# Turning the attention query and key blocks through the vector engine's block transpose and the DRAM scratch, in place of tensor-engine transposes, during the QKV projection

A Trainium2 kernel in raw Bass, reviewed for correctness before it was run.

## The reference

~~~python
import math
import jax, jax.numpy as jnp
from jax import lax
import numpy as np
D_MODEL = 2048
BATCH = 1
SEQ = 256
DEPTH = 1
HEAD_DIM = 128
A_Q_HEADS = 8
A_KV_HEADS = 2
A_WINDOW = 128
A_BLOCK = 128
B_HEADS = 8
GRID_W = 64
B_WIN_R = 8
B_WIN_C = 16
B_QBLK_R = 8
B_QBLK_C = 16
D_FF = 5632
MACARON_W = 0.5
RMS_EPS = 1e-6
NEG_INF = -1e30
A_Q_W = A_Q_HEADS * HEAD_DIM
A_KV_W = A_KV_HEADS * HEAD_DIM
B_W = B_HEADS * HEAD_DIM
IN_PROJ_W = A_Q_W + 2 * A_KV_W + 3 * B_W + 2 * D_MODEL
kernel_name = "hybrid_window_gqa_natten2d_macaron"
def rms_norm(x, g):
    xf = x.astype(jnp.float32)
    y = xf * lax.rsqrt(jnp.mean(xf * xf, axis=-1, keepdims=True) + RMS_EPS)
    return (y * g.astype(jnp.float32)).astype(x.dtype)
def swiglu_ffn(x, w_in, w_out):
    g, u = jnp.split(x @ w_in, 2, axis=-1)
    return (jax.nn.silu(g) * u) @ w_out
def alibi_slopes(n_heads):
    return np.array([2.0 ** (-8.0 * (i + 1) / n_heads) for i in range(n_heads)], dtype=np.float32)
def windowed_gqa(q, k, v, sink):
    b, s, hq, d = q.shape
    hkv = k.shape[2]
    grp = hq // hkv
    nb = s // A_BLOCK
    nshift = 1 + 2 * (A_WINDOW // A_BLOCK)
    span = nshift * A_BLOCK
    pad = ((0, 0), (A_WINDOW, A_WINDOW), (0, 0), (0, 0))
    kp = jnp.pad(k, pad)
    vp = jnp.pad(v, pad)
    kb = jnp.concatenate([kp[:, j * A_BLOCK: j * A_BLOCK + s].reshape(b, nb, A_BLOCK, hkv, d)
                          for j in range(nshift)], axis=2)
    vb = jnp.concatenate([vp[:, j * A_BLOCK: j * A_BLOCK + s].reshape(b, nb, A_BLOCK, hkv, d)
                          for j in range(nshift)], axis=2)
    qb = q.reshape(b, nb, A_BLOCK, hkv, grp, d)
    scores = jnp.einsum('bnqkgd,bnskd->bnkgqs', qb, kb).astype(jnp.float32) * (d ** -0.5)
    a = np.arange(A_BLOCK)[:, None]
    jj = np.arange(span)[None, :]
    absd = np.abs(a + A_WINDOW - jj).astype(np.float32)
    key_pos = np.arange(nb)[:, None, None] * A_BLOCK - A_WINDOW + jj[None]
    valid = (absd[None] <= A_WINDOW) & (key_pos >= 0) & (key_pos < s)
    slopes = alibi_slopes(hq).reshape(hkv, grp, 1, 1)
    bias = jnp.asarray(-slopes * absd[None, None])
    logits = jnp.where(jnp.asarray(valid)[None, :, None, None], scores + bias[None, None], NEG_INF)
    sink_l = jnp.broadcast_to(sink.astype(jnp.float32).reshape(1, 1, hkv, grp, 1, 1),
                              logits.shape[:-1] + (1,))
    p = jax.nn.softmax(jnp.concatenate([logits, sink_l], axis=-1), axis=-1)[..., :-1]
    out = jnp.einsum('bnkgqs,bnskd->bnqkgd', p.astype(v.dtype), vb)
    return out.reshape(b, s, hq * d)
def neighbourhood_attention_2d(q, k, v, rpb):
    b, s, h, d = q.shape
    rows = s // GRID_W
    kr = min(B_WIN_R, rows)
    kc = min(B_WIN_C, GRID_W)
    qr = math.gcd(rows, B_QBLK_R)
    qc = math.gcd(GRID_W, B_QBLK_C)
    lr = min(qr + kr - 1, rows)
    lc = min(qc + kc - 1, GRID_W)
    nrb = rows // qr
    ncb = GRID_W // qc
    rs = np.clip(np.arange(rows) - kr // 2, 0, rows - kr)
    cs = np.clip(np.arange(GRID_W) - kc // 2, 0, GRID_W - kc)
    key_rows = np.minimum(rs[::qr], rows - lr)[:, None] + np.arange(lr)
    key_cols = np.minimum(cs[::qc], GRID_W - lc)[:, None] + np.arange(lc)
    q_rows = np.arange(nrb)[:, None] * qr + np.arange(qr)
    q_cols = np.arange(ncb)[:, None] * qc + np.arange(qc)
    dr = key_rows[:, None, :] - q_rows[:, :, None]
    dc = key_cols[:, None, :] - q_cols[:, :, None]
    rstart = rs[q_rows][:, :, None]
    cstart = cs[q_cols][:, :, None]
    vr = (key_rows[:, None, :] >= rstart) & (key_rows[:, None, :] < rstart + kr)
    vc = (key_cols[:, None, :] >= cstart) & (key_cols[:, None, :] < cstart + kc)
    full = (nrb, ncb, qr, qc, lr, lc)
    valid = (vr[:, None, :, None, :, None] & vc[None, :, None, :, None, :]).reshape(nrb, ncb, qr * qc, lr * lc)
    ridx = np.broadcast_to(np.clip(dr + B_WIN_R - 1, 0, 2 * B_WIN_R - 2)[:, None, :, None, :, None], full)
    cidx = np.broadcast_to(np.clip(dc + B_WIN_C - 1, 0, 2 * B_WIN_C - 2)[None, :, None, :, None, :], full)
    ridx = ridx.reshape(nrb, ncb, qr * qc, lr * lc)
    cidx = cidx.reshape(nrb, ncb, qr * qc, lr * lc)
    bias = rpb.astype(jnp.float32)[:, ridx, cidx].transpose(1, 2, 0, 3, 4)
    def gather_blocks(t):
        t5 = t.reshape(b, rows, GRID_W, h, d)
        tr = jnp.take(t5, key_rows.reshape(-1), axis=1).reshape(b, nrb, lr, GRID_W, h, d)
        tb = jnp.take(tr, key_cols.reshape(-1), axis=3).reshape(b, nrb, lr, ncb, lc, h, d)
        return tb.transpose(0, 1, 3, 2, 4, 5, 6).reshape(b, nrb, ncb, lr * lc, h, d)
    qg = q.reshape(b, nrb, qr, ncb, qc, h, d).transpose(0, 1, 3, 2, 4, 5, 6).reshape(b, nrb, ncb, qr * qc, h, d)
    kg = gather_blocks(k)
    vg = gather_blocks(v)
    scores = jnp.einsum('bijqhd,bijkhd->bijhqk', qg, kg).astype(jnp.float32) * (d ** -0.5)
    logits = jnp.where(jnp.asarray(valid)[None, :, :, None], scores + bias[None], NEG_INF)
    p = jax.nn.softmax(logits, axis=-1)
    out = jnp.einsum('bijhqk,bijkhd->bijqhd', p.astype(v.dtype), vg)
    out = out.reshape(b, nrb, ncb, qr, qc, h * d).transpose(0, 1, 3, 2, 4, 5)
    return out.reshape(b, s, h * d)
def hybrid_mixer(u, w_in, b_gate, sink_a, rpb_b, w_up_a, w_up_b, w_out):
    b, s, _ = u.shape
    cuts = np.cumsum([A_Q_W, A_KV_W, A_KV_W, B_W, B_W, B_W, D_MODEL]).tolist()
    qa, ka, va, qb, kb, vb, ga, gb = jnp.split(u @ w_in, cuts, axis=-1)
    bga, bgb = jnp.split(b_gate, 2)
    ya = windowed_gqa(qa.reshape(b, s, A_Q_HEADS, HEAD_DIM),
                      ka.reshape(b, s, A_KV_HEADS, HEAD_DIM),
                      va.reshape(b, s, A_KV_HEADS, HEAD_DIM), sink_a) @ w_up_a
    yb = neighbourhood_attention_2d(qb.reshape(b, s, B_HEADS, HEAD_DIM),
                                    kb.reshape(b, s, B_HEADS, HEAD_DIM),
                                    vb.reshape(b, s, B_HEADS, HEAD_DIM), rpb_b) @ w_up_b
    m = jax.nn.sigmoid(ga + bga) * ya + jax.nn.sigmoid(gb + bgb) * yb
    return m @ w_out
def setup_inputs(seed: int = 0) -> dict:
    key = jax.random.key(seed)
    ks = jax.random.split(key, 20)
    f32 = jnp.float32
    def w(k, shape, fan_in):
        return jax.random.normal(k, shape, f32) * (fan_in ** -0.5)
    def gain(k):
        return 1.0 + 0.05 * jax.random.normal(k, (DEPTH, D_MODEL), f32)
    return {
        "x": jax.random.normal(ks[0], (BATCH, SEQ, D_MODEL), f32),
        "ffn1_pre_g": gain(ks[1]),
        "ffn1_w_in": w(ks[2], (DEPTH, D_MODEL, 2 * D_FF), D_MODEL),
        "ffn1_w_out": w(ks[3], (DEPTH, D_FF, D_MODEL), D_FF),
        "ffn1_post_g": gain(ks[4]),
        "mix_pre_g": gain(ks[5]),
        "w_in": w(ks[6], (DEPTH, D_MODEL, IN_PROJ_W), D_MODEL),
        "b_gate": 0.01 * jax.random.normal(ks[7], (DEPTH, 2 * D_MODEL), f32),
        "sink_a": jax.random.normal(ks[8], (DEPTH, A_Q_HEADS), f32),
        "rpb_b": 0.02 * jax.random.normal(ks[9], (DEPTH, B_HEADS, 2 * B_WIN_R - 1, 2 * B_WIN_C - 1), f32),
        "w_up_a": w(ks[10], (DEPTH, A_Q_W, D_MODEL), A_Q_W),
        "w_up_b": w(ks[11], (DEPTH, B_W, D_MODEL), B_W),
        "w_out": w(ks[12], (DEPTH, D_MODEL, D_MODEL), D_MODEL),
        "mix_post_g": gain(ks[13]),
        "ffn2_pre_g": gain(ks[14]),
        "ffn2_w_in": w(ks[15], (DEPTH, D_MODEL, 2 * D_FF), D_MODEL),
        "ffn2_w_out": w(ks[16], (DEPTH, D_FF, D_MODEL), D_FF),
        "ffn2_post_g": gain(ks[17]),
    }
def reference(x, ffn1_pre_g, ffn1_w_in, ffn1_w_out, ffn1_post_g, mix_pre_g, w_in, b_gate, sink_a,
              rpb_b, w_up_a, w_up_b, w_out, mix_post_g, ffn2_pre_g, ffn2_w_in, ffn2_w_out, ffn2_post_g):
    h = x
    for l in range(DEPTH):
        f1 = swiglu_ffn(rms_norm(h, ffn1_pre_g[l]), ffn1_w_in[l], ffn1_w_out[l])
        h = h + MACARON_W * rms_norm(f1, ffn1_post_g[l])
        mix = hybrid_mixer(rms_norm(h, mix_pre_g[l]), w_in[l], b_gate[l], sink_a[l], rpb_b[l],
                           w_up_a[l], w_up_b[l], w_out[l])
        h = h + rms_norm(mix, mix_post_g[l])
        f2 = swiglu_ffn(rms_norm(h, ffn2_pre_g[l]), ffn2_w_in[l], ffn2_w_out[l])
        h = h + MACARON_W * rms_norm(f2, ffn2_post_g[l])
    return h
_drawn_inputs = setup_inputs
def setup_inputs(seed=0):
    import zlib
    import numpy as np
    out = dict(_drawn_inputs(seed))
    spreads = {}
    factors = {'b_gate': 8.0, 'rpb_b': 6.602, 'ffn2_post_g': 3.582}
    for name, (base, spread) in spreads.items():
        noise = np.random.default_rng([zlib.crc32(name.encode()), seed]).standard_normal(out[name].shape)
        drawn = base * np.exp(spread * noise) if base else spread * noise
        out[name] = __import__('jax').numpy.asarray(drawn.astype(out[name].dtype))
    for name, factor in factors.items():
        out[name] = (out[name] * factor).astype(out[name].dtype)
    return out
~~~

## The kernel before

This version passed the check below.

Parts that the change does not touch are left out, as marked.

~~~python
import concourse.bass as bass
from concourse import mybir
import numpy as np
F32 = mybir.dt.float32
F32R = mybir.dt.float32r
ALU = mybir.AluOpType
ACT = mybir.ActivationFunctionType
AX = mybir.AxisListType
P = 128
SEQ = 256
TT = SEQ // P
D = 2048
DC = D // P
DFF = 5632
FC = DFF // P
NB = 512
QK_BLOCKS = 9
GATE_BLOCKS = 2 * D // NB
A_Q, A_KV, B_H = 8, 2, 8
HD = 128
SCALE = HD ** -0.5
GRID_W, ROWS = 64, SEQ // 64
RPB_C = 31
RPB_USED = 2 * ROWS - 1
PADW = 2 * GRID_W - 1
EPS = 1e-6
RAW = 4
WS = 8
SKEW = 8
UNITS = 24
RPB_FIRST = 32
RPB_EVERY = 36
WARM = 16
FFN_IN_BLOCKS = 2 * DFF // NB
OUT_BLOCKS = D // NB
C_F1IN = 0
C_F1OUT = C_F1IN + FFN_IN_BLOCKS * DC
C_QKV = C_F1OUT + OUT_BLOCKS * FC
C_GATE = C_QKV + QK_BLOCKS * DC
C_UP = C_GATE + GATE_BLOCKS * DC
C_WOUT = C_UP + OUT_BLOCKS * 2 * A_Q
C_F2IN = C_WOUT + OUT_BLOCKS * DC
C_F2OUT = C_F2IN + FFN_IN_BLOCKS * DC
C_END = C_F2OUT + OUT_BLOCKS * FC
B_F1IN = 0
B_F1OUT = B_F1IN + FFN_IN_BLOCKS
B_QKV = B_F1OUT + OUT_BLOCKS
B_GATE = B_QKV + QK_BLOCKS
B_UP = B_GATE + GATE_BLOCKS
B_WOUT = B_UP + 2 * OUT_BLOCKS
B_F2IN = B_WOUT + OUT_BLOCKS
B_F2OUT = B_F2IN + FFN_IN_BLOCKS
B_END = B_F2OUT + OUT_BLOCKS
M_F1 = 0
M_MIX = FFN_IN_BLOCKS // 2
M_F2 = M_MIX + OUT_BLOCKS
Z_F1 = 0
Z_MIX = FFN_IN_BLOCKS // 2
Z_F2 = Z_MIX + OUT_BLOCKS - 1
QK_HEADS = [(0, 4), (4, 4), (8, 2), (10, 4), (14, 4), (18, 4), (22, 4)]
SLOPES = [2.0 ** (-8.0 * (i + 1) / A_Q) for i in range(A_Q)]
def freed_before(b):
    return b // 2 * TT
def chunks_through(b):
    for first_b, first_c, chunks in ((B_F2OUT, C_F2OUT, FC), (B_F2IN, C_F2IN, DC), (B_WOUT, C_WOUT, DC), (B_UP, C_UP, 8),
                                     (B_QKV, C_QKV, DC), (B_F1OUT, C_F1OUT, FC), (B_F1IN, C_F1IN, DC)):
        if b >= first_b:
            return first_c + (b - first_b + 1) * chunks
def in_second_ring(c):
    return any(n - WS <= c < n or n + WS <= c < n + 2 * WS for n in (C_QKV, C_F2IN))
def slots_of(c):
    return 2 * WS if any(n - WS <= c < n + 2 * WS for n in (C_QKV, C_F2IN)) else WS
def roots_through(norm, t=0):
    return norm + norm // 2 + 1 + (t if norm % 2 else 0)
def unit_tile(u):
    if u < 2 * SKEW:
        return u % SKEW, range(u // SKEW, u // SKEW + 1)
    return u - SKEW, range(TT)
def layer_kernel(nc, x, ffn1_pre_g, ffn1_w_in, ffn1_w_out, ffn1_post_g, mix_pre_g, w_in, b_gate,
# ... lines 80 to 83 left out
    with ctx:
# ... lines 85 to 93 left out
        XH, _ = place("XH", [P, DC, SEQ], F32R)
        XL, o_xl = place("XL", [P, DC, SEQ], F32R)
        MH, o_m = place("MH", [P, FC, SEQ], F32R)
        ML, _ = place("ML", [P, FC, SEQ], F32R)
        raw, _ = place("raw", [P, RAW, 2, NB], F32)
        WH, _ = place("WH", [P, WS, NB], F32R)
        WL, _ = place("WL", [P, WS, NB], F32R)
# ... lines 101 to 117 left out
        QT, _ = place("QT", [P, 26, SEQ], F32, o); o += 26 * SEQ * 4
        V, _ = place("V", [P, TT, 10 * HD], F32, o); o += TT * 10 * HD * 4
# ... lines 120 to 122 left out
        YH, _ = place("YH", [P, 8, 2, SEQ], F32R, o); o += 8 * 2 * SEQ * 4
# ... lines 124 to 128 left out
        EH, _ = place("EH", [P, WS, NB], F32R, o_m)
        EL, _ = place("EL", [P, WS, NB], F32R, o_m + FC * SEQ * 4)
# ... lines 131 to 136 left out
        Z, _ = place("Z", [P, TT, NB], F32, o_yl + 4096)
        Y, _ = place("Y", [P, TT, NB], F32, o_yl + 8192)
        Zmix, _ = place("Zmix", [P, TT, NB], F32, o_m)
        Ymix, _ = place("Ymix", [P, TT, NB], F32, o_m + 4096)
        zscr = nc.dram_tensor("turned_blocks", [TT * P * NB], F32)
        rscr = nc.dram_tensor("rpb_padded", [B_H * RPB_USED * GRID_W * PADW], F32)
        acc = ctx.enter_context(nc.psum_tensor("acc", [P, 4, NB], F32))
        tp = ctx.enter_context(nc.psum_tensor("tp", [P, 4, NB], F32))
        def weight_hi(c):
            return (EH if in_second_ring(c) else WH)[:, c % WS, :]
        def weight_lo(c):
            return (EL if in_second_ring(c) else WL)[:, c % WS, :]
        def turned(u):
            return tp[:, u % 4, 0:len(unit_tile(u)[1]) * P]
        def unit_of(x, u):
            c, tiles = unit_tile(u)
            return x[:, c, tiles[0] * P:(tiles[-1] + 1) * P]
        def sem(name):
            return ctx.enter_context(nc.semaphore(name))
        xT_landed = [sem(f"xT_landed{i}") for i in range(OUT_BLOCKS)]
        x_landed = [sem(f"x_landed{i}") for i in range(OUT_BLOCKS)]
        raw_landed = [sem(f"raw_landed{i}") for i in range(RAW)]
        gain_landed, sink_landed, post_gain_landed, gate_bias_landed, masks_landed = map(
            sem, ["gain_landed", "sink_landed", "post_gain_landed", "gate_bias_landed", "masks_landed"])
        rpb_landed = [sem(f"rpb_landed{i}") for i in range(B_H)]
        ident_ready, consts_ready, gain_ready, bias_ready = map(
            sem, ["ident_ready", "consts_ready", "gain_ready", "bias_ready"])
        pad_zeroed, pad_landed, pad_stored = map(sem, ["pad_zeroed", "pad_landed", "pad_stored"])
        hi_ready, lo_ready, chunk_done = sem("hi_ready"), sem("lo_ready"), sem("chunk_done")
        half_done = sem("half_done")
        acc_freed = [sem("acc_freed0"), sem("acc_freed1")]
        h_ready, xt_turned, xt_hi, xt_lo = map(sem, ["h_ready", "xt_turned", "xt_hi", "xt_lo"])
        squares_ready, ms_ready, rstd_ready = map(sem, ["squares_ready", "ms_ready", "rstd_ready"])
        m_ready, mt_turned, mt_hi, mt_lo = map(sem, ["m_ready", "mt_turned", "mt_hi", "mt_lo"])
        blocks_turned, blocks_stored, blocks_landed = map(sem, ["blocks_turned", "blocks_stored", "blocks_landed"])
        qt_turned, qt_act, qt_dve = map(sem, ["qt_turned", "qt_act", "qt_dve"])
        scores_done, logits_ready, nmax_ready, exp_ready, prob_ready = map(
            sem, ["scores_done", "logits_ready", "nmax_ready", "exp_ready", "prob_ready"])
        prob_turned, probT_ready, y_done, y_hi, y_lo = map(
            sem, ["prob_turned", "probT_ready", "y_done", "y_hi", "y_lo"])
        sig_ready = sem("sig_ready")
        dve_step = sem("dve_step")
        stored = sem("stored")
        W1I, W1O, WIN, WOUT = ffn1_w_in[0], ffn1_w_out[0], w_in[0], w_out[0]
        W2I, W2O, UPA, UPB = ffn2_w_in[0], ffn2_w_out[0], w_up_a[0], w_up_b[0]
        x_tiles = x.rearrange("b (t p) d -> p (b t) d", p=P)
        out_tiles = out.rearrange("b (t p) d -> p (b t) d", p=P)
        block = ctx.enter_context(nc.Block())
        @block.sync
        def _(sp):
# ... lines 187 to 189 left out
            def fetch_blocks(y, units, di):
                sp.wait_ge(blocks_stored, 16 * units + 16 * di)
                for j in range(4):
                    src = bass.AP(zscr, j * P, [[NB, 32], [32 * NB, TT * 4], [1, P]])
                    sp.dma_start(y[32 * j:32 * j + 32, :, :].rearrange("p t (i f) -> p (t i) f", i=4), src).then_inc(blocks_landed, 16)
            def load(chunk, weights, chunks, col, more=0, units=None, di=0, at=0, z=Z, y=Y):
                for k in range(0, chunks, 2):
                    if units is not None and k == at:
# ... lines 198 to 205 left out
            def ffn(c_in, c_out, wi, wo, z0, begun=0):
                if not begun:
                    load(c_in, wi, DC, 0)
                    begun = DC
                last = DFF // NB - 1
                load(c_in + begun, wi[(begun - DC) * P:, :], 2 * DC - begun, DFF)
                load(c_in + 2 * DC, wi, DC, NB)
                with sp.Fori(1, last) as i:
                    load(c_in + DC, wi, DC, i * NB + DFF, i * (2 * DC), z0, i)
                    load(c_in + 2 * DC, wi, DC, i * NB + NB, i * (2 * DC))
                load(c_out - DC, wi, DC, 2 * DFF - NB, 0, z0 + last)
                for b in range(OUT_BLOCKS):
                    if b == 0:
                        load(c_out, wo, FC, 0, 0, z0 + last + 1, 0, 16)
                    else:
                        load(c_out + b * FC, wo, FC, b * NB)
            sp.dma_start(gainsT[:, :], pre_gains).then_inc(gain_landed, 16)
            for j in range(OUT_BLOCKS):
                sp.dma_start(xT[:, 4 * j:4 * j + 4, :], x_turned[:, 4 * j:4 * j + 4, :]).then_inc(xT_landed[j], 16)
                load(C_F1IN + 2 * j, W1I[2 * j * P:, :], 2, 0)
            load(C_F1IN + 8, W1I[8 * P:, :], 4, 0)
            for j in range(2):
                sp.dma_start(h[:, :, j * NB:(j + 1) * NB], x_tiles[:, :, j * NB:(j + 1) * NB]).then_inc(x_landed[j], 16)
                load(C_F1IN + 12 + 2 * j, W1I[(12 + 2 * j) * P:, :], 2, 0)
            for j in range(2, 4):
                sp.dma_start(h[:, :, j * NB:(j + 1) * NB], x_tiles[:, :, j * NB:(j + 1) * NB]).then_inc(x_landed[j], 16)
                load(C_F1IN + DC + 2 * j - 4, W1I[(2 * j - 4) * P:, :], 2, DFF)
            ffn(C_F1IN, C_F1OUT, W1I, W1O, Z_F1, DC + 4)
            for b in range(QK_BLOCKS + GATE_BLOCKS):
                load(C_QKV + b * DC, WIN, DC, b * NB)
            for u in range(OUT_BLOCKS):
                if u < 2:
                    load(C_UP + u * 16, UPA, 8, u * NB)
                else:
                    load(C_UP + u * 16, UPA, 8, u * NB, 0, Z_MIX + u - 1, 0, 0, Zmix, Ymix)
                load(C_UP + u * 16 + 8, UPB, 8, u * NB)
            load(C_WOUT, WOUT, DC, 0, 0, Z_F2, 0, 0, Zmix, Ymix)
            for b in range(1, OUT_BLOCKS):
                load(C_WOUT + b * DC, WOUT, DC, b * NB)
            ffn(C_F2IN, C_F2OUT, W2I, W2O, Z_F2)
            for t in range(TT):
                for j in range(OUT_BLOCKS):
# ... lines 248 to 251 left out
        def _(pool):
            pool.memset(ident[:, :], 0.0).then_inc(ident_ready, 1)
            pool.wait_ge(ident_ready, 1)
            pool.affine_select(out=ident[:, :], in_=ident[:, :], compare_op=ALU.not_equal, fill=1.0, base=0,
                               pattern=[[-1, P]], channel_multiplier=1).then_inc(ident_ready, 1)
            pool.dma_start(sink[:, :], sink_a.broadcast_to([P, A_Q])).then_inc(sink_landed, 16)
# ... lines 258 to 280 left out
            for t in range(TT):
                inverse_root_of(1, t)
            pool.wait_ge(chunk_done, C_QKV)
            pool.dma_start(distA[:, :, :], alibi_dist.rearrange("(t p) k -> p t k", p=P)).then_inc(masks_landed, 16)
            pool.dma_start(maskB[:, :, :], natten_mask.rearrange("(t p) k -> p t k", p=P)).then_inc(masks_landed, 16)
            inverse_root(2)
            for hd in range(B_H):
                for r in range(ROWS):
                    pool.wait_ge(chunk_done, C_QKV + hd * DC + 12 + 4 * r)
                    half = slice((r % 2) * GRID_W, (r % 2 + 1) * GRID_W)
                    first = (hd * RPB_USED + ROWS - 1 - r) * GRID_W * PADW + GRID_W - 1
# ... lines 292 to 311 left out
        def _(act):
            def split_hi(c, more=0):
                if c % 2 == 0:
                    act.wait_ge(raw_landed[c // 2 % RAW], 16 * (c // 2 // RAW + 1) + more * (16 // (2 * RAW)))
                if c >= WS:
                    act.wait_ge(chunk_done, c - slots_of(c) + 1 + more)
                act.activation(weight_hi(c), raw[:, c // 2 % RAW, c % 2, :], ACT.Copy).then_inc(hi_ready, 1)
            def first_hi(c):
                act.wait_ge(xT_landed[c // 4], 16)
                act.activation(XH[:, c, :], xT[:, c, :], ACT.Copy, scale=gainT[:, c:c + 1]).then_inc(xt_hi, 1)
            def normed_hi(n, u):
                c = unit_tile(u)[0]
# ... lines 324 to 338 left out
            def silu_gate(b, norm, z_before=None, di=0):
# ... lines 340 to 343 left out
                for t in range(TT):
                    act.activation(tmp[:, t, :], acc[:, 2 * (b % 2) + t, :], ACT.Silu,
                                   scale=rstd[:, norm, t:t + 1]).then_inc(acc_freed[b % 2], 1)
            def turned_hi(dst, first):
                act.wait_ge(mt_turned, 2)
                for t in range(TT):
                    act.activation(dst[:, first:first + 4, t * P:(t + 1) * P],
                                   tp[:, t, :].rearrange("p (a b) -> p a b", a=4), ACT.Copy).then_inc(mt_hi, 1)
            def fetched_hi(y, z, dst, first, di=0):
                act.wait_ge(blocks_landed, 64 * (z + 1) + 64 * di)
                for t in range(TT):
                    act.activation(dst[:, bass.ds(first, 4), t * P:(t + 1) * P].rearrange("p a (i s) -> p a i s", i=4),
                                   y[:, t, :].rearrange("p (i a s) -> p a i s", i=4, a=4), ACT.Copy).then_inc(mt_hi, 1)
            def out_squares(b, norm, j):
                act.wait_ge(chunk_done, chunks_through(b))
# ... lines 359 to 396 left out
            def ffn(c_in, c_out, b_in, b_out, z0, norm, n):
# ... lines 398 to 403 left out
                for c in range(DC):
                    split_hi(c_in + DC + c)
                    if n == 0 and c < 6:
                        h_square(0, c // TT + 1, c % TT)
                    if c == (14 if n == 0 else 8):
                        silu_gate(b_in, norm)
                for c in range(DC):
# ... lines 411 to 423 left out
                    if c == 5:
                        fetched_hi(Y, z0 + last - 1, MH, 4 * last - 4)
                    if c == 8:
                        silu_gate(b_out - 2, norm, z0 + last)
                for b in range(OUT_BLOCKS):
                    for c in range(FC):
                        split_hi(c_out + b * FC + c)
                        if b == 0 and c == 22:
                            fetched_hi(Y, z0 + last, MH, 4 * last)
                        if b and c == 8:
                            out_squares(b_out + b - 1, norm + 1, b - 1)
            def copy_qt(q, first, k):
                act.wait_ge(qt_turned, q + 1)
                act.activation(QT[:, first:first + k, 0:P], tp[:, 2, 0:k * P].rearrange("p (a b) -> p a b", a=k),
                               ACT.Copy).then_inc(qt_act, 1)
            def exps(n, hd, a_head):
                act.wait_ge(nmax_ready, n + 1)
                if a_head:
                    act.activation(esink[:, n, :], nmax[:, n, :], ACT.Exp, bias=sink[:, hd:hd + 1]).then_inc(exp_ready, 1)
                for t in range(TT):
                    act.activation(prob[n % 2][:, t, :], prob[n % 2][:, t, :], ACT.Exp, bias=nmax[:, n, t:t + 1],
                                   accum_out=psum_[:, n, t:t + 1]).then_inc(exp_ready, 1)
            def copy_probT(n):
                act.wait_ge(prob_turned, n + 1)
                if n:
                    act.wait_ge(y_done, n)
                act.activation(probT[:, :, :], tp[:, 1, :].rearrange("p (a b) -> p a b", a=TT),
                               ACT.Copy).then_inc(probT_ready, 1)
            def split_y_hi(n, hd, a):
                act.wait_ge(y_done, n + 1)
                act.activation(YH[:, hd, a, :], tp[:, 2, 0:SEQ], ACT.Copy).then_inc(y_hi, 1)
            def finish_heads(c, g):
                if c == 2:
# ... lines 457 to 460 left out
            def sigmoids(u):
                for side in range(2):
                    b = B_GATE + side * OUT_BLOCKS + u
                    act.wait_ge(acc_freed[b % 2], freed_before(b) + TT)
                    for t in range(TT):
                        g = gates[:, t, side * D + u * NB:side * D + (u + 1) * NB]
                        act.activation(g, g, ACT.Sigmoid).then_inc(sig_ready, 1)
            act.wait_ge(ident_ready, 2)
            act.activation(neghalf[:, :], ident[:, 0:TT], ACT.Copy, scale=0.0, bias=-0.5).then_inc(consts_ready, 1)
            act.wait_ge(mt_lo, 1)
            ffn(C_F1IN, C_F1OUT, B_F1IN, B_F1OUT, Z_F1, 0, 0)
            enter(1, C_QKV, B_QKV - 1)
            for b in range(1, QK_BLOCKS):
                for c in range(DC):
                    split_hi(C_QKV + b * DC + c)
                    if c == 12 and b - 1 < len(QK_HEADS):
                        copy_qt(b - 1, *QK_HEADS[b - 1])
            act.wait_ge(sink_landed, 16)
            for g in range(GATE_BLOCKS):
                for c in range(DC):
                    split_hi(C_GATE + g * DC + c)
                    if g:
                        finish_heads(c, g - 1)
                    if c == 9:
                        exps(2 * g, g, False)
                    if c == 11:
                        exps(2 * g + 1, g, True)
                    if c == 15:
                        copy_probT(2 * g)
            for u in range(OUT_BLOCKS):
                for c in range(16):
# ... lines 492 to 496 left out
                    if u >= 2 and c == 5:
                        fetched_hi(Ymix, Z_MIX + u - 2, XH, 4 * (u - 2))
            for b in range(OUT_BLOCKS):
                for c in range(DC):
# ... lines 501 to 512 left out
        def _(dve):
# ... lines 514 to 539 left out
            def gate_times_up(b, norm, di=0):
                dve.wait_ge(chunk_done, chunks_through(b) + 2 * DC * di)
                dve.wait_ge(acc_freed[(b - 1) % 2], freed_before(b - 1) + TT + 2 * di)
                dve.wait_ge(rstd_ready, roots_through(norm))
                for t in range(TT):
                    dve.scalar_tensor_tensor(out=tmp[:, t, :], in0=acc[:, 2 * (b % 2) + t, :],
                                             scalar=rstd[:, norm, t:t + 1], in1=tmp[:, t, :],
                                             op0=ALU.mult, op1=ALU.mult).then_inc(acc_freed[b % 2], 1)
                dve.wait_ge(acc_freed[b % 2], freed_before(b) + TT + 2 * di)
                turn_blocks(Z)
            def turn_blocks(z):
                for t in range(TT):
                    dve.transpose(z[:, t, :].rearrange("p (j a s) -> p a j s", j=4, a=4),
                                  tmp[:, t, :].rearrange("p (a j s) -> p a j s", a=4, j=4)).then_inc(blocks_turned, 1)
            def fetched_lo(y, j, hi, lo, first, di=0):
                for t in range(TT):
                    dve.wait_ge(mt_hi, TT * j + t + 1 + TT * di)
                    dve.tensor_tensor(lo[:, bass.ds(first, 4), t * P:(t + 1) * P].rearrange("p a (i s) -> p a i s", i=4),
                                      y[:, t, :].rearrange("p (i a s) -> p a i s", i=4, a=4),
                                      hi[:, bass.ds(first, 4), t * P:(t + 1) * P].bitcast(F32).rearrange("p a (i s) -> p a i s", i=4),
                                      ALU.subtract).then_inc(mt_lo, 1)
            def turned_lo(j, hi, lo, first):
                for t in range(TT):
                    dve.wait_ge(mt_hi, TT * j + t + 1)
# ... lines 564 to 567 left out
            def times_post_gain(b, n, j, gp, weight, t):
                dve.wait_ge(post_gain_landed, 16 * (n + 1))
                dve.wait_ge(squares_ready, TT * OUT_BLOCKS * (2 * n + 1) + TT * j + t + 1)
                dve.scalar_tensor_tensor(out=fg[:, t, j * NB:(j + 1) * NB], in0=acc[:, 2 * (b % 2) + t, :],
                                         scalar=weight, in1=gp[:, j * NB:(j + 1) * NB],
                                         op0=ALU.mult, op1=ALU.mult).then_inc(acc_freed[b % 2], 1)
            def block_times_post_gain(b, n, j, gp, weight):
                dve.wait_ge(chunk_done, chunks_through(b))
# ... lines 576 to 583 left out
            def scaled(b_last, n, t):
                dve.wait_ge(acc_freed[(b_last - 1) % 2], freed_before(b_last - 1) + TT)
                dve.wait_ge(acc_freed[b_last % 2], freed_before(b_last) + t + 1)
                dve.wait_ge(rstd_ready, roots_through(2 * n + 1, t))
            def update_h(n, t, j):
# ... lines 589 to 629 left out
            def ffn(c_in, c_out, b_in, b_out, m0, norm, n):
                if n == 0:
# ... lines 632 to 634 left out
                    for c in range(DC):
                        split_lo(c_in + DC + c)
                        if c == 8:
                            dve.wait_ge(squares_ready, TT * OUT_BLOCKS)
                            mean_square(0)
                else:
                    for c in range(DC):
                        split_lo(c_in + DC + c)
# ... lines 643 to 662 left out
                        split_lo(c_out + b * FC + c)
                        if b == 0 and c == 8:
                            gate_times_up(b_out - 1, norm)
                        if b == 0 and c == 22:
                            fetched_lo(Y, m0 + last, MH, ML, 4 * last)
                        if b and c == 8:
                            block_times_post_gain(b_out + b - 1, n, b - 1, gp_ffn, 0.5)
            def read_qkv(q):
                b = B_QKV + q
                dve.wait_ge(chunk_done, chunks_through(b))
                if q == 0:
                    dve.wait_ge(rstd_ready, roots_through(2))
                else:
                    dve.wait_ge(qt_turned, min(q, len(QK_HEADS)))
                for t in range(TT):
                    a, r = acc[:, 2 * (b % 2) + t, :], rstd[:, 2, t:t + 1]
                    if q in (0, 1, 3, 4):
                        dve.tensor_scalar(tmp[:, t, :], a, r, SCALE, ALU.mult, ALU.mult).then_inc(acc_freed[b % 2], 1)
                    elif q in (5, 6):
                        dve.tensor_scalar(tmp[:, t, :], a, r, None, ALU.mult).then_inc(acc_freed[b % 2], 1)
                    elif q == 2:
                        half = A_KV * HD
                        dve.tensor_scalar(tmp[:, t, 0:half], a[:, 0:half], r, None, ALU.mult)
                        dve.tensor_scalar(V[:, t, 0:half], a[:, half:2 * half], r, None, ALU.mult).then_inc(acc_freed[b % 2], 1)
                    else:
                        v0 = A_KV * HD + (q - 7) * NB
                        dve.tensor_scalar(V[:, t, v0:v0 + NB], a, r, None, ALU.mult).then_inc(acc_freed[b % 2], 1)
            def mask_bias(hd):
                dve.wait_ge(masks_landed, 32)
                dve.wait_ge(rpb_landed[hd], 16 * ROWS)
                dve.tensor_tensor(biasB[:, hd, :, :], biasB[:, hd, :, :], maskB[:, :, :], ALU.add).then_inc(bias_ready, 1)
            def copy_qt(q, first, k):
                dve.wait_ge(qt_turned, q + 1)
                dve.tensor_copy(QT[:, first:first + k, P:2 * P],
                                tp[:, 3, 0:k * P].rearrange("p (a b) -> p a b", a=k)).then_inc(qt_dve, 1)
            def read_gate(g):
                b = B_GATE + g
                dve.wait_ge(chunk_done, chunks_through(b))
                dve.wait_ge(gate_bias_landed, 16 * TT * (g + 1))
                for t in range(TT):
                    o = gates[:, t, g * NB:(g + 1) * NB]
                    dve.scalar_tensor_tensor(out=o, in0=acc[:, 2 * (b % 2) + t, :], scalar=rstd[:, 2, t:t + 1], in1=o,
                                             op0=ALU.mult, op1=ALU.add).then_inc(acc_freed[b % 2], 1)
            def logits(n, hd, a_head):
                dve.wait_ge(scores_done, n + 1)
                if n >= 2:
                    dve.wait_ge(prob_turned, n - 1)
                else:
                    dve.wait_ge(qt_turned, len(QK_HEADS))
                    dve.wait_ge(bias_ready, B_H)
                s = tp[:, 3 if a_head else 0, :].rearrange("p (t k) -> p t k", t=TT)
                if a_head:
                    dve.scalar_tensor_tensor(out=prob[n % 2][:, :, :], in0=distA[:, :, :], scalar=-SLOPES[hd], in1=s,
                                             op0=ALU.mult, op1=ALU.add).then_inc(logits_ready, 1)
                else:
                    dve.tensor_tensor(prob[n % 2][:, :, :], s, biasB[:, hd, :, :], ALU.add).then_inc(logits_ready, 1)
                dve.wait_ge(logits_ready, n + 1)
                done(dve.reduce_max(smax[:, n, :], prob[n % 2][:, :, :], AX.X))
                if a_head:
                    dve.tensor_scalar(nmax[:, n, :], smax[:, n, :], sink[:, hd:hd + 1], -1.0, ALU.max, ALU.mult).then_inc(nmax_ready, 1)
                else:
                    dve.tensor_scalar(nmax[:, n, :], smax[:, n, :], -1.0, None, ALU.mult).then_inc(nmax_ready, 1)
            def probabilities(n, hd, a_head):
                dve.wait_ge(exp_ready, 5 * hd + (5 if a_head else 2))
                if a_head:
                    done(dve.tensor_tensor(psum_[:, n, :], psum_[:, n, :], esink[:, n, :], ALU.add))
# ... lines 729 to 731 left out
            def split_y_lo(n, hd, a):
                dve.wait_ge(y_hi, n + 1)
                dve.tensor_tensor(YL[:, hd, a, :], tp[:, 2, 0:SEQ], YH[:, hd, a, :].bitcast(F32),
                                  ALU.subtract).then_inc(y_lo, 1)
            def mix_a(u):
# ... lines 737 to 739 left out
                for t in range(TT):
                    dve.tensor_tensor(tmp[:, t, :], acc[:, 2 * (b % 2) + t, :], gates[:, t, u * NB:(u + 1) * NB],
                                      ALU.mult).then_inc(acc_freed[b % 2], 1)
            def mix_b(u):
                b = B_UP + 2 * u + 1
                dve.wait_ge(chunk_done, chunks_through(b))
                for t in range(TT):
                    g = gates[:, t, D + u * NB:D + (u + 1) * NB]
                    dve.tensor_tensor(g, acc[:, 2 * (b % 2) + t, :], g, ALU.mult).then_inc(acc_freed[b % 2], 1)
                for x in (b - 1, b):
                    dve.wait_ge(acc_freed[x % 2], freed_before(x) + TT)
                for t in range(TT):
                    g = gates[:, t, D + u * NB:D + (u + 1) * NB]
                    dve.tensor_tensor(tmp[:, t, :], tmp[:, t, :], g, ALU.add).then_inc(m_ready, 1)
                if u < OUT_BLOCKS - 1:
                    dve.wait_ge(m_ready, TT * (u + 1))
                    turn_blocks(Zmix)
            dve.wait_ge(gain_landed, 16)
            dve.tensor_copy(gainT[:, :], gainsT[:, :]).then_inc(mt_lo, 1)
            dve.wait_ge(mt_lo, 1)
            ffn(C_F1IN, C_F1OUT, B_F1IN, B_F1OUT, M_F1, 0, 0)
            enter(1, C_QKV, B_QKV - 1, gp_ffn, 0.5)
            for b in range(1, QK_BLOCKS):
                for c in range(DC):
                    split_lo(C_QKV + b * DC + c)
                    if c == 8:
                        read_qkv(b - 1)
                    if c == 12 and b - 1 < len(QK_HEADS):
                        copy_qt(b - 1, *QK_HEADS[b - 1])
                    if b >= 2 and c == 14:
                        mask_bias(b - 2)
            dve.wait_ge(sink_landed, 16)
            dve.wait_ge(masks_landed, 32)
            for g in range(GATE_BLOCKS):
                for c in range(DC):
                    split_lo(C_GATE + g * DC + c)
                    if c == 4 and g == 0:
                        mask_bias(B_H - 1)
                    if c == 2 and g:
                        split_y_lo(2 * g - 2, g - 1, 1)
                    if c == 5 and g:
# ... lines 781 to 830 left out
        def _(pe):
            def half(c, b, t, hi, lo, first, last):
                a, tok = acc[:, 2 * (b % 2) + t, :], slice(t * P, (t + 1) * P)
                pe.matmul(a, hi[:, tok], weight_hi(c), start=first, stop=False)
                pe.matmul(a, hi[:, tok], weight_lo(c), start=False, stop=False)
                return pe.matmul(a, lo[:, tok], weight_hi(c), start=False, stop=last)
            def chunk(c, b, hi, lo, first, last, more=0):
                pe.wait_ge(lo_ready, c + 1 + more)
                for t in range(TT):
# ... lines 840 to 854 left out
            def acc_free(b, di=0):
                if freed_before(b):
                    pe.wait_ge(acc_freed[b % 2], freed_before(b) + 2 * di)
            def turn_h(n, u):
                c, tiles = unit_tile(u)
# ... lines 860 to 862 left out
                for k, t in enumerate(tiles):
                    tr = pe.transpose(tp[:, u % 4, k * P:(k + 1) * P], h[:, t, c * P:(c + 1) * P], ident[:, :])
                tr.then_inc(xt_turned, 1)
            def first_block(c0, b):
                acc_free(b)
# ... lines 868 to 892 left out
            def turn_m():
                for t in range(TT):
                    for a in range(4):
                        tr = pe.transpose(tp[:, t, a * P:(a + 1) * P], tmp[:, t, a * P:(a + 1) * P], ident[:, :])
                tr.then_inc(mt_turned, 1)
            def ffn(c_in, c_out, b_in, b_out, m0, n):
                acc_free(b_in + 1)
# ... lines 900 to 910 left out
                for c in range(DC):
                    chunk(c_out - DC + c, b, XH[:, c, :], XL[:, c, :], c == 0, c == DC - 1)
                for j in range(OUT_BLOCKS - 1):
                    b = b_out + j
                    acc_free(b)
                    for c in range(FC):
                        if j == 0 and c == 0:
                            pe.wait_ge(mt_lo, 1 + TT * (m0 + last))
                        if j == 0 and c == 4 * last:
                            pe.wait_ge(mt_lo, 1 + TT * (m0 + last + 1))
                        chunk(c_out + j * FC + c, b, MH[:, c, :], ML[:, c, :], c == 0, c == FC - 1)
                skewed_block(c_out + (OUT_BLOCKS - 1) * FC, b_out + OUT_BLOCKS - 1, FC, MH, ML, n)
            def turn_qk(q, k):
                b = B_QKV + q
                pe.wait_ge(acc_freed[b % 2], freed_before(b) + TT)
                if q:
                    pe.wait_ge(qt_act, q)
                    pe.wait_ge(qt_dve, q)
                for t in range(TT):
                    for a in range(k):
                        tr = pe.transpose(tp[:, 2 + t, a * P:(a + 1) * P], tmp[:, t, a * P:(a + 1) * P], ident[:, :])
                tr.then_inc(qt_turned, 1)
            def scores(n, qi, ki, bank):
                if n == 0:
                    pe.wait_ge(qt_act, len(QK_HEADS))
                    pe.wait_ge(qt_dve, len(QK_HEADS))
                if n >= 2:
                    pe.wait_ge(logits_ready, n - 1)
                for t in range(TT):
                    mm = pe.matmul(tp[:, bank, t * SEQ:(t + 1) * SEQ], QT[:, qi, t * P:(t + 1) * P], QT[:, ki, :],
                                   start=True, stop=True)
                mm.then_inc(scores_done, 1)
            def turn_prob(n):
                pe.wait_ge(prob_ready, TT * (n + 1))
                if n:
                    pe.wait_ge(probT_ready, n)
                for kt in range(TT):
                    for t in range(TT):
                        o = kt * SEQ + t * P
                        tr = pe.transpose(tp[:, 1, o:o + P], prob[n % 2][:, t, kt * P:(kt + 1) * P], ident[:, :])
                tr.then_inc(prob_turned, 1)
            def weighted_values(n, v0):
                if n == 0:
                    for b in (B_GATE - 2, B_GATE - 1):
                        pe.wait_ge(acc_freed[b % 2], freed_before(b) + TT)
                pe.wait_ge(probT_ready, n + 1)
                if n:
                    pe.wait_ge(y_lo, n)
                for kt in range(TT):
                    mm = pe.matmul(tp[:, 2, 0:SEQ], V[:, kt, v0:v0 + HD], probT[:, kt, :], start=kt == 0, stop=kt == TT - 1)
                mm.then_inc(y_done, 1)
            pe.wait_ge(ident_ready, 2)
            for k in range(WARM):
                tr = pe.transpose(tp[:, 3, 0:P], ident[:, :], ident[:, :])
            tr.then_inc(mt_turned, 1)
            first_block(C_F1IN, B_F1IN)
            ffn(C_F1IN, C_F1OUT, B_F1IN, B_F1OUT, M_F1, 1)
            enter(1, C_QKV, B_QKV)
            for j in range(1, QK_BLOCKS):
                acc_free(B_QKV + j)
                for c in range(DC):
                    if c == 3 and j - 1 < len(QK_HEADS):
                        turn_qk(j - 1, QK_HEADS[j - 1][1])
                    chunk(C_QKV + j * DC + c, B_QKV + j, XH[:, c, :], XL[:, c, :], c == 0, c == DC - 1)
            for g in range(GATE_BLOCKS):
                acc_free(B_GATE + g)
                for c in range(DC):
                    if c == 0:
                        scores(2 * g, 10 + g, 18 + g, 0)
                        scores(2 * g + 1, g, 8 + g // 4, 3)
                    if c == 7:
                        turn_prob(2 * g)
                    if c == 9:
                        turn_prob(2 * g + 1)
                    if c == 10:
# ... lines 986 to 1014 left out
INPUTS = ["x", "ffn1_pre_g", "ffn1_w_in", "ffn1_w_out", "ffn1_post_g", "mix_pre_g", "w_in", "b_gate", "sink_a",
# ... lines 1016 to 1024 left out
def kernel(**inputs):
# ... lines 1026 to 1035 left out
    args = [nc.dram_tensor(n, a.shape, mybir.dt.from_np(a.dtype), kind="ExternalInput").ap() for n, a in arrays.items()]
    out = nc.dram_tensor("out_h", (1, SEQ, D), F32, kind="ExternalOutput").ap()
# ... lines 1038 to 1041 left out
~~~

## The change

The change takes the q/k transposes off the tensor engine so that the QKV matmul stream runs without interruptions. Each of the seven q/k blocks is scaled into `tmp`, turned in 32x32 blocks into `Z`, stored to `zscr`, fetched back into `Y` with the partition blocks swapped, and copied into `QT` by the scalar engine (tile 0) and the vector engine (tile 1). It reuses the path of the FFN blocks, with seven more units numbered from `Z_QK`. The semaphore `qt_turned` and the function `turn_qk` go away.

~~~diff
--- before.py
+++ after.py
@@ -54,9 +54,10 @@
 M_F1 = 0
 M_MIX = FFN_IN_BLOCKS // 2
 M_F2 = M_MIX + OUT_BLOCKS
 Z_F1 = 0
-Z_MIX = FFN_IN_BLOCKS // 2
+Z_QK = FFN_IN_BLOCKS // 2
+Z_MIX = Z_QK + 7
 Z_F2 = Z_MIX + OUT_BLOCKS - 1
 QK_HEADS = [(0, 4), (4, 4), (8, 2), (10, 4), (14, 4), (18, 4), (22, 4)]
 SLOPES = [2.0 ** (-8.0 * (i + 1) / A_Q) for i in range(A_Q)]
 def freed_before(b):
@@ -168,9 +169,9 @@
         h_ready, xt_turned, xt_hi, xt_lo = map(sem, ["h_ready", "xt_turned", "xt_hi", "xt_lo"])
         squares_ready, ms_ready, rstd_ready = map(sem, ["squares_ready", "ms_ready", "rstd_ready"])
         m_ready, mt_turned, mt_hi, mt_lo = map(sem, ["m_ready", "mt_turned", "mt_hi", "mt_lo"])
         blocks_turned, blocks_stored, blocks_landed = map(sem, ["blocks_turned", "blocks_stored", "blocks_landed"])
-        qt_turned, qt_act, qt_dve = map(sem, ["qt_turned", "qt_act", "qt_dve"])
+        qt_act, qt_dve = map(sem, ["qt_act", "qt_dve"])
         scores_done, logits_ready, nmax_ready, exp_ready, prob_ready = map(
             sem, ["scores_done", "logits_ready", "nmax_ready", "exp_ready", "prob_ready"])
         prob_turned, probT_ready, y_done, y_hi, y_lo = map(
             sem, ["prob_turned", "probT_ready", "y_done", "y_hi", "y_lo"])
@@ -231,9 +232,12 @@
                 sp.dma_start(h[:, :, j * NB:(j + 1) * NB], x_tiles[:, :, j * NB:(j + 1) * NB]).then_inc(x_landed[j], 16)
                 load(C_F1IN + DC + 2 * j - 4, W1I[(2 * j - 4) * P:, :], 2, DFF)
             ffn(C_F1IN, C_F1OUT, W1I, W1O, Z_F1, DC + 4)
             for b in range(QK_BLOCKS + GATE_BLOCKS):
-                load(C_QKV + b * DC, WIN, DC, b * NB)
+                if 2 <= b < 2 + len(QK_HEADS):
+                    load(C_QKV + b * DC, WIN, DC, b * NB, 0, Z_QK + b - 1)
+                else:
+                    load(C_QKV + b * DC, WIN, DC, b * NB)
             for u in range(OUT_BLOCKS):
                 if u < 2:
                     load(C_UP + u * 16, UPA, 8, u * NB)
                 else:
@@ -432,11 +436,11 @@
                             fetched_hi(Y, z0 + last, MH, 4 * last)
                         if b and c == 8:
                             out_squares(b_out + b - 1, norm + 1, b - 1)
             def copy_qt(q, first, k):
-                act.wait_ge(qt_turned, q + 1)
-                act.activation(QT[:, first:first + k, 0:P], tp[:, 2, 0:k * P].rearrange("p (a b) -> p a b", a=k),
-                               ACT.Copy).then_inc(qt_act, 1)
+                act.wait_ge(blocks_landed, 64 * (Z_QK + q + 1))
+                act.activation(QT[:, first:first + k, 0:P].rearrange("p a (i s) -> p a i s", i=4),
+                               Y[:, 0, :].rearrange("p (i a s) -> p a i s", i=4, a=4)[:, 0:k, :, :], ACT.Copy).then_inc(qt_act, 1)
             def exps(n, hd, a_head):
                 act.wait_ge(nmax_ready, n + 1)
                 if a_head:
                     act.activation(esink[:, n, :], nmax[:, n, :], ACT.Exp, bias=sink[:, hd:hd + 1]).then_inc(exp_ready, 1)
@@ -472,10 +476,10 @@
             enter(1, C_QKV, B_QKV - 1)
             for b in range(1, QK_BLOCKS):
                 for c in range(DC):
                     split_hi(C_QKV + b * DC + c)
-                    if c == 12 and b - 1 < len(QK_HEADS):
-                        copy_qt(b - 1, *QK_HEADS[b - 1])
+                    if c == 5 and b >= 2:
+                        copy_qt(b - 2, *QK_HEADS[b - 2])
             act.wait_ge(sink_landed, 16)
             for g in range(GATE_BLOCKS):
                 for c in range(DC):
                     split_hi(C_GATE + g * DC + c)
@@ -671,10 +675,8 @@
                 b = B_QKV + q
                 dve.wait_ge(chunk_done, chunks_through(b))
                 if q == 0:
                     dve.wait_ge(rstd_ready, roots_through(2))
-                else:
-                    dve.wait_ge(qt_turned, min(q, len(QK_HEADS)))
                 for t in range(TT):
                     a, r = acc[:, 2 * (b % 2) + t, :], rstd[:, 2, t:t + 1]
                     if q in (0, 1, 3, 4):
                         dve.tensor_scalar(tmp[:, t, :], a, r, SCALE, ALU.mult, ALU.mult).then_inc(acc_freed[b % 2], 1)
@@ -686,16 +688,19 @@
                         dve.tensor_scalar(V[:, t, 0:half], a[:, half:2 * half], r, None, ALU.mult).then_inc(acc_freed[b % 2], 1)
                     else:
                         v0 = A_KV * HD + (q - 7) * NB
                         dve.tensor_scalar(V[:, t, v0:v0 + NB], a, r, None, ALU.mult).then_inc(acc_freed[b % 2], 1)
+                if q < len(QK_HEADS):
+                    dve.wait_ge(acc_freed[b % 2], freed_before(b) + TT)
+                    turn_blocks(Z)
             def mask_bias(hd):
                 dve.wait_ge(masks_landed, 32)
                 dve.wait_ge(rpb_landed[hd], 16 * ROWS)
                 dve.tensor_tensor(biasB[:, hd, :, :], biasB[:, hd, :, :], maskB[:, :, :], ALU.add).then_inc(bias_ready, 1)
             def copy_qt(q, first, k):
-                dve.wait_ge(qt_turned, q + 1)
-                dve.tensor_copy(QT[:, first:first + k, P:2 * P],
-                                tp[:, 3, 0:k * P].rearrange("p (a b) -> p a b", a=k)).then_inc(qt_dve, 1)
+                dve.wait_ge(blocks_landed, 64 * (Z_QK + q + 1))
+                dve.tensor_copy(QT[:, first:first + k, P:2 * P].rearrange("p a (i s) -> p a i s", i=4),
+                                Y[:, 1, :].rearrange("p (i a s) -> p a i s", i=4, a=4)[:, 0:k, :, :]).then_inc(qt_dve, 1)
             def read_gate(g):
                 b = B_GATE + g
                 dve.wait_ge(chunk_done, chunks_through(b))
                 dve.wait_ge(gate_bias_landed, 16 * TT * (g + 1))
@@ -707,9 +712,8 @@
                 dve.wait_ge(scores_done, n + 1)
                 if n >= 2:
                     dve.wait_ge(prob_turned, n - 1)
                 else:
-                    dve.wait_ge(qt_turned, len(QK_HEADS))
                     dve.wait_ge(bias_ready, B_H)
                 s = tp[:, 3 if a_head else 0, :].rearrange("p (t k) -> p t k", t=TT)
                 if a_head:
                     dve.scalar_tensor_tensor(out=prob[n % 2][:, :, :], in0=distA[:, :, :], scalar=-SLOPES[hd], in1=s,
@@ -761,12 +765,12 @@
             enter(1, C_QKV, B_QKV - 1, gp_ffn, 0.5)
             for b in range(1, QK_BLOCKS):
                 for c in range(DC):
                     split_lo(C_QKV + b * DC + c)
+                    if c == 5 and b >= 2:
+                        copy_qt(b - 2, *QK_HEADS[b - 2])
                     if c == 8:
                         read_qkv(b - 1)
-                    if c == 12 and b - 1 < len(QK_HEADS):
-                        copy_qt(b - 1, *QK_HEADS[b - 1])
                     if b >= 2 and c == 14:
                         mask_bias(b - 2)
             dve.wait_ge(sink_landed, 16)
             dve.wait_ge(masks_landed, 32)
@@ -919,18 +923,8 @@
                         if j == 0 and c == 4 * last:
                             pe.wait_ge(mt_lo, 1 + TT * (m0 + last + 1))
                         chunk(c_out + j * FC + c, b, MH[:, c, :], ML[:, c, :], c == 0, c == FC - 1)
                 skewed_block(c_out + (OUT_BLOCKS - 1) * FC, b_out + OUT_BLOCKS - 1, FC, MH, ML, n)
-            def turn_qk(q, k):
-                b = B_QKV + q
-                pe.wait_ge(acc_freed[b % 2], freed_before(b) + TT)
-                if q:
-                    pe.wait_ge(qt_act, q)
-                    pe.wait_ge(qt_dve, q)
-                for t in range(TT):
-                    for a in range(k):
-                        tr = pe.transpose(tp[:, 2 + t, a * P:(a + 1) * P], tmp[:, t, a * P:(a + 1) * P], ident[:, :])
-                tr.then_inc(qt_turned, 1)
             def scores(n, qi, ki, bank):
                 if n == 0:
                     pe.wait_ge(qt_act, len(QK_HEADS))
                     pe.wait_ge(qt_dve, len(QK_HEADS))
@@ -968,10 +962,8 @@
             enter(1, C_QKV, B_QKV)
             for j in range(1, QK_BLOCKS):
                 acc_free(B_QKV + j)
                 for c in range(DC):
-                    if c == 3 and j - 1 < len(QK_HEADS):
-                        turn_qk(j - 1, QK_HEADS[j - 1][1])
                     chunk(C_QKV + j * DC + c, B_QKV + j, XH[:, c, :], XL[:, c, :], c == 0, c == DC - 1)
             for g in range(GATE_BLOCKS):
                 acc_free(B_GATE + g)
                 for c in range(DC):
~~~

## The check

The check is the build for the chip, then a run in the instruction-level simulator with its race detector on. The run must end, and the outputs must be finite and agree with the reference within bounds. The ways it can end:

A. it passes
B. a data race: two accesses to the same memory (SBUF, PSUM or DRAM) that nothing orders, a PSUM bank conflict among them
C. a semaphore race: a wait that different increments can meet, or an increment or clear that is not ordered with a wait and can change what the wait sees
D. deadlock or hang: instructions wait on each other for ever, whether the build finds the cycle, the simulator stops, or the run times out
E. NaN or inf turns up in an output or on the way
F. wrong values: finite, but they differ from the reference by more than the check allows
G. a read of memory that was never written or still holds another tile's data, or an access out of bounds
H. the build refuses the kernel: no space, an operand or instruction that the hardware rules do not allow, or a check of the builder such as low-precision accumulation
I. the chip stops the program with an error

## The review, before the run

**Unit counts.** F1 uses units 0 to 10, so `Z_QK = 11`. The loads for b = 2..8 pass `Z_QK + b - 1` = 12..18, one per turned block q = 0..6. `Z_MIX` becomes 18; its loads pass 19 and 20, and `C_WOUT` passes `Z_F2` = 21. `turn_blocks` adds TT per unit under `if q < len(QK_HEADS)`, and a fetch adds 4 x 16. `copy_qt` waits for `64 * (Z_QK + q + 1)`, which is the running total through unit q. `mt_hi` and `mt_lo` get no new increments, so the `M_*` bases stay right.

**Progress.** DVE turns q at b = q+1, c = 8, and needs chunk 16(q+1)+8 and `chunk_done` through block q. SP stores q before loading chunk 16(q+2), by which time those chunks have been issued. `copy_qt(q)` follows at b = q+2, c = 5. FFN pairs keep the same distances (turn at c = 8, load with `at=0`, read at c = 5). The eight-chunk UPA load also serves a reader at c = 5, so the unseen fetch point must lie within the first eight chunks. No cycle appears.

**`Z` reuse.** Before `read_qkv(q+1)` at c = 8, DVE has run `copy_qt(q)` at c = 5. That waits for the landing of unit q, which follows `blocks_stored`. The store has therefore finished reading `Z`. `zscr` is covered too, because the fetch of q has landed before the next turn.

**`Y` reuse.** DVE's own read precedes its next turn. ACT's read of `Y[:, 0, :]` has no direct wait from DVE, unlike `fetched_lo`, which waits on `mt_hi`. The order comes from the weight stream. DVE's `split_lo` for c = 6..8 needs the matching `hi_ready`, which ACT raises after `copy_qt` in program order. The turn, store and next fetch follow. The body of `split_lo` is not shown, but it must wait for the high part that it subtracts. The same chain keeps ACT's `blocks_landed` wait ahead of the next unit's increments.

**`tmp`.** The transpose reads after `acc_freed[b % 2] >= freed_before(b) + TT`. For q = 2 the `tmp` write carries no increment, but the later V write on the same engine does; the old PE reader relied on the same fact. Columns 256..511 then hold q = 1 values, which are written, finite and never copied because k = 2. The next `tmp` write follows a landing wait on the previous unit. If `prob` shares `tmp`, `scores_done` already lies behind all seven `QT` copies.

**PSUM.** `tp` is idle during QKV after `enter` now. `scores` at n = 0 still waits for seven of `qt_act` and of `qt_dve`. ACT and DVE raise these after their `tp` reads in `enter`, so banks 0 to 3 are safe to overwrite. `acc` keeps its waits.

**Layout.** `z[32i+s', (j a s)] = tmp[32i+s, (a j s')]`. The fetch puts this at `y[32j+s', t, (i a s)]`. The copy writes `QT[32j+s', first+a, 32i+s]`, which is feature by token, and the slice `[:, 0:k]` selects heads. The copies are fp32. Trips b = 2..8 cover all seven entries of `QK_HEADS`.

**Least trusted place.** `Z` and `Y` sit at `o_yl + 4096` and `o_yl + 8192`, and are now live during QKV. As the names suggest, this is YL's space, at heads 2..5. YL is first written in the gate phase, behind `scores`, so YL itself is safe. The left-out placements matter: `biasB` has YL's size, 2048 bytes a head, and pool fills it during QKV. SBUF looks too tight for `biasB` to stand alone. Sharing with YH would be harmless; sharing with YL would race with `Z` and `Y`. The shown lines do not settle this. The separate `Zmix` and `Ymix` show that the author watched for such overlaps.

Chances: A 0.70, B 0.16, C 0.02, D 0.04, E 0.01, F 0.04, G 0.01, H 0.02, I 0.00.

Forecast: A.

## The result

The version passed the check.

## An earlier try

An earlier version of this change failed with a data race:

~~~text
RaceCondition: Single-core race (core 0)
WRITE(Z_89) without proper synchronization with prior op READ(Z_89) that updates blocks_stored to 192, but this WRITE only waited on blocks_stored >= 176. The prior op is SDMA packets on HWDGE queue of SP (qSPDynamicHW) engines 0,1,2,3,4,5,6,7,8,9,10,11,12,13,14,15 (#344 on engine 0).
Prior Instruction I-538 :  SP DMACopy wait:S[blocks_turned]>=22 out=[dt.float32@turned_blocks_set:[[512, 128], [65536, 2], [1, 512]]] in=[dt.float32@Z_89_set:[[1024, 128], [512, 2], [1, 512]]] queue=qSPDynamicHW mode=Copy oob_is_err=True cce_op=AluOpType.bypass single_packet=False ant_dge_precooked=True  update:S[blocks_stored]+=16
Current Instruction I-5500 : DVE StreamTranspose wait:S[acc_freed0]>=28 out=[dt.float32@Z_89_set:[[1024, 128], [32, 4], [128, 4], [1, 32]]] in=[dt.float32@tmp_57_set:[[1024, 128], [1, 512]]]  update:S[blocks_turned]++1
~~~

From that version to this one:

~~~diff
--- before.py
+++ after.py
@@ -228,19 +228,19 @@
             for j in range(2):
                 sp.dma_start(h[:, :, j * NB:(j + 1) * NB], x_tiles[:, :, j * NB:(j + 1) * NB]).then_inc(x_landed[j], 16)
                 load(C_F1IN + 12 + 2 * j, W1I[(12 + 2 * j) * P:, :], 2, 0)
             for j in range(2, 4):
                 sp.dma_start(h[:, :, j * NB:(j + 1) * NB], x_tiles[:, :, j * NB:(j + 1) * NB]).then_inc(x_landed[j], 16)
                 load(C_F1IN + DC + 2 * j - 4, W1I[(2 * j - 4) * P:, :], 2, DFF)
             ffn(C_F1IN, C_F1OUT, W1I, W1O, Z_F1, DC + 4)
             for b in range(QK_BLOCKS + GATE_BLOCKS):
                 if 2 <= b < 2 + len(QK_HEADS):
-                    load(C_QKV + b * DC, WIN, DC, b * NB, 0, Z_QK + b - 2)
+                    load(C_QKV + b * DC, WIN, DC, b * NB, 0, Z_QK + b - 1)
                 else:
                     load(C_QKV + b * DC, WIN, DC, b * NB)
             for u in range(OUT_BLOCKS):
                 if u < 2:
                     load(C_UP + u * 16, UPA, 8, u * NB)
                 else:
                     load(C_UP + u * 16, UPA, 8, u * NB, 0, Z_MIX + u - 1, 0, 0, Zmix, Ymix)
                 load(C_UP + u * 16 + 8, UPB, 8, u * NB)
             load(C_WOUT, WOUT, DC, 0, 0, Z_F2, 0, 0, Zmix, Ymix)
~~~

## Why

**The unit number handed to `load`.** The earlier try decides this place. `fetch_blocks` waits on `16 * units + 16 * di`, so `units + di` is the count of stored units including the present one, not an index from zero. In the FFN loop `load(c_in + DC, wi, DC, i * NB + DFF, i * (2 * DC), z0, i)` passes z0 + 1 in total for the first unit.

`FFN_IN_BLOCKS` is 22, so the first FFN uses units 0 to 10 and `Z_QK` is 11. The passing line gives `Z_QK + b - 1`, which is 12 at b = 2 and 18 at b = 8. `copy_qt(0)` waits for 64 x 12 landed, which is twelve units of four fetches.

The earlier try had `Z_QK + b - 2`, which is 11 at b = 2. Its store waited only for `S[blocks_turned]>=22`. Eleven units of two turns already meet that, so the store did not wait for the turn of q = 0. The tool names that store (it brings `blocks_stored` to 192, the twelfth) and a DVE transpose that waited on `S[acc_freed0]>=28`. `B_QKV` is 26, so `freed_before(26) + TT` is 28 and this is the turn of q = 0. It wrote `Z` while nothing ordered it after the store's read: the write "only waited on blocks_stored >= 176", eleven units. Between the two versions only that line differs, and the race is gone.

**Later bases.** `Z_MIX = Z_QK + 7` makes the mixer loads pass 19 and 20 and `C_WOUT` pass 21. The second FFN starts with 21 + 1 = 22. A base left at 11 would have let later stores go before their turns in the same way (not run).

**`Z` and `Y` from block to block.** In trip b, DVE runs `copy_qt(b - 2, ...)` at c = 5 and `read_qkv(b - 1)` at c = 8. The first waits for the unit of q = b - 2 to land. That follows its store, so the next `turn_blocks(Z)` cannot overtake the store's read. This argument needs the store to have waited for the right turn count. Moving the DVE copy back to c = 12 would remove the direct wait (not run). ACT's read of `Y[:, 0, :]` is ordered before the next fetch through the weight chunks, if `split_lo` waits for `hi_ready` as its subtraction requires.

**`tmp`.** The transpose follows `dve.wait_ge(acc_freed[b % 2], freed_before(b) + TT)`. For q = 2 the tail of each `tmp` row is old but written, and `[:, 0:k, :, :]` with k = 2 leaves it out.

**Layout.** The printed store pattern `[[512, 128], [65536, 2], [1, 512]]` places row (t, p) at (128t + p) x 512, so the fetch step of `32 * NB` walks t and i together. The rearranged copy then gives feature by token, with four token blocks i and head a.

**PSUM.** `scores` at n = 0 still waits for seven of `qt_act` and of `qt_dve`. The dropped `qt_turned` waits kept order with tensor-engine transposes (reads of `tmp`, writes of `tp`) that no longer exist.

**Not settled.** The placement of `biasB` and other left-out tensors cannot be read here. The pass shows that no overlap with `Z` and `Y` came out as a race or a wrong value. Whether the change saves time is not shown.

## On a chip

No chip run is shown, so the speed of the extra trip through DRAM and the agreement of values on silicon stay open. The order of store, fetch and copy rests on full completion counts of `blocks_stored` and `blocks_landed` in the code, which the Trainium skill's page "DMA: Bandwidth & Descriptors" gives as the ordering a kernel author has between dependent DMAs.

## The review in hindsight

The forecast was right. The step that decided it was the count "pass `Z_QK + b - 1` = 12..18, one per turned block", matched with `64 * (Z_QK + q + 1)` in `copy_qt`. The earlier try failed at exactly that number.

One weakness is real. The review never quoted `sp.wait_ge(blocks_stored, 16 * units + 16 * di)`, which shows that the argument counts units through the present one. Its claim that "The store has therefore finished reading `Z`" depends on that meaning: with 11 at b = 2 the store could be issued before the turn, and the same sentence would have sounded just as sound. It named the hidden placements as the least trusted place, and the race it left open was there. The unit base was the more fragile spot, and it could be checked from printed lines.

## What to carry to other kernels

When a change inserts new units into a shared store-and-fetch path, work out from the waits whether its number is an index or a count through the present unit. Then check the first new unit against the semaphore value already reached: a wait that earlier work has already met does not order the new unit's work, and in the earlier try it let a DMA's read of `Z` race with the write it was meant to follow. Check the last new unit and every later base as well, since all of them count on the same running totals.
